# A change to a kernel

A Trainium2 kernel in Tile for eight cores. Each change is traced through the code before it is run; then its result is given, and at the end why.

## The reference

~~~python
import math
import jax, jax.numpy as jnp
from jax import lax
import numpy as np
D_MODEL = 1024
BATCH = 1
SEQ = 256
DEPTH = 2
HEAD_DIM = 64
V_DIM = 2 * HEAD_DIM
ATTN_W = D_MODEL // 2
N_HEADS = ATTN_W // V_DIM
QK_W = N_HEADS * 2 * HEAD_DIM
CONV_W = D_MODEL // 2
CONV_K = 3
N_CONV_GROUPS = 8
D_FF = (((8 * D_MODEL) // 3 + 255) // 256) * 256
NUM_BUCKETS = 32
MAX_EXACT = NUM_BUCKETS // 2
MAX_DISTANCE = 128
Q_BLOCK = 128
NORM_EPS = 1e-6
SUBLN_EPS = 1e-5
COL_SIZES = (QK_W, QK_W, ATTN_W, CONV_W, CONV_W, CONV_W, D_MODEL, D_MODEL)
IN_COLS = sum(COL_SIZES)
kernel_name = "hybrid_diffattn_shortconv_macaron"
def rmsnorm(x, g, eps=NORM_EPS):
    xf = x.astype(jnp.float32)
    y = xf * lax.rsqrt(jnp.mean(xf * xf, axis=-1, keepdims=True) + eps)
    return (y * g.astype(jnp.float32)).astype(x.dtype)
def swiglu(h, w_gate, w_up, w_down):
    return (jax.nn.silu(h @ w_gate) * (h @ w_up)) @ w_down
def t5_causal_bucket(dist):
    n = jnp.maximum(dist, 0)
    is_small = n < MAX_EXACT
    nf = jnp.maximum(n, MAX_EXACT).astype(jnp.float32)
    large = MAX_EXACT + (jnp.log(nf / MAX_EXACT) / math.log(MAX_DISTANCE / MAX_EXACT)
                         * (NUM_BUCKETS - MAX_EXACT)).astype(jnp.int32)
    large = jnp.minimum(large, NUM_BUCKETS - 1)
    return jnp.where(is_small, n, large)
def diff_attention(q1, q2, k1, k2, v, rel_bias, lam):
    T = q1.shape[2]
    n_blocks = T // Q_BLOCK
    k_pos = jnp.arange(T, dtype=jnp.int32)
    def one_block(i):
        start = i * Q_BLOCK
        q1b = lax.dynamic_slice_in_dim(q1, start, Q_BLOCK, axis=2)
        q2b = lax.dynamic_slice_in_dim(q2, start, Q_BLOCK, axis=2)
        q_pos = start + jnp.arange(Q_BLOCK, dtype=jnp.int32)
        dist = q_pos[:, None] - k_pos[None, :]
        bias = jnp.transpose(rel_bias.astype(jnp.float32)[t5_causal_bucket(dist)], (2, 0, 1))
        visible = dist >= 0
        s1 = jnp.einsum('bhqd,bhkd->bhqk', q1b, k1).astype(jnp.float32) + bias
        s2 = jnp.einsum('bhqd,bhkd->bhqk', q2b, k2).astype(jnp.float32) + bias
        p1 = jax.nn.softmax(jnp.where(visible, s1, -jnp.inf), axis=-1)
        p2 = jax.nn.softmax(jnp.where(visible, s2, -jnp.inf), axis=-1)
        p = (p1 - lam * p2).astype(v.dtype)
        return jnp.einsum('bhqk,bhkd->bhqd', p, v)
    out = lax.map(one_block, jnp.arange(n_blocks, dtype=jnp.int32))
    nb, b, h, qb, dv = out.shape
    return jnp.transpose(out, (1, 0, 3, 2, 4)).reshape(b, nb * qb, h, dv)
def causal_depthwise_conv(u, w):
    c = u.shape[-1]
    return lax.conv_general_dilated(
        u, w[:, None, :].astype(u.dtype), window_strides=(1,), padding=[(CONV_K - 1, 0)],
        dimension_numbers=('NWC', 'WIO', 'NWC'), feature_group_count=c)
def setup_float32(seed: int = 0) -> dict:
    key = jax.random.key(0)
    ks = jax.random.split(key, 24)
    nrm = lambda k, shape, fan_in, s=1.0: jax.random.normal(k, shape, jnp.float32) * (s * fan_in ** -0.5)
    gain = lambda k, shape: 1.0 + 0.05 * jax.random.normal(k, shape, jnp.float32)
    return {
        "x": jax.random.normal(ks[0], (BATCH, SEQ, D_MODEL), jnp.float32),
        "norm_ffn1_g": gain(ks[1], (DEPTH, D_MODEL)),
        "ffn1_w_gate": nrm(ks[2], (DEPTH, D_MODEL, D_FF), D_MODEL),
        "ffn1_w_up": nrm(ks[3], (DEPTH, D_MODEL, D_FF), D_MODEL),
        "ffn1_w_down": nrm(ks[4], (DEPTH, D_FF, D_MODEL), D_FF),
        "norm_mix_g": gain(ks[5], (DEPTH, D_MODEL)),
        "w_in": nrm(ks[6], (DEPTH, D_MODEL, IN_COLS), D_MODEL),
        "lambda_q1": 0.1 * jax.random.normal(ks[7], (DEPTH, HEAD_DIM), jnp.float32),
        "lambda_k1": 0.1 * jax.random.normal(ks[8], (DEPTH, HEAD_DIM), jnp.float32),
        "lambda_q2": 0.1 * jax.random.normal(ks[9], (DEPTH, HEAD_DIM), jnp.float32),
        "lambda_k2": 0.1 * jax.random.normal(ks[10], (DEPTH, HEAD_DIM), jnp.float32),
        "subln_g": gain(ks[11], (DEPTH, V_DIM)),
        "rel_bias": 0.5 * jax.random.normal(ks[12], (NUM_BUCKETS, N_HEADS), jnp.float32),
        "conv_w": nrm(ks[13], (DEPTH, CONV_K, CONV_W), CONV_K),
        "w_branch_attn": nrm(ks[14], (DEPTH, ATTN_W, D_MODEL), ATTN_W),
        "w_branch_conv": nrm(ks[15], (DEPTH, CONV_W, D_MODEL), CONV_W),
        "w_out": nrm(ks[16], (DEPTH, D_MODEL, D_MODEL), D_MODEL),
        "norm_ffn2_g": gain(ks[17], (DEPTH, D_MODEL)),
        "ffn2_w_gate": nrm(ks[18], (DEPTH, D_MODEL, D_FF), D_MODEL),
        "ffn2_w_up": nrm(ks[19], (DEPTH, D_MODEL, D_FF), D_MODEL),
        "ffn2_w_down": nrm(ks[20], (DEPTH, D_FF, D_MODEL), D_FF),
        "final_g": gain(ks[21], (D_MODEL,)),
    }
def reference_float32(x, norm_ffn1_g, ffn1_w_gate, ffn1_w_up, ffn1_w_down, norm_mix_g, w_in,
              lambda_q1, lambda_k1, lambda_q2, lambda_k2, subln_g, rel_bias, conv_w,
              w_branch_attn, w_branch_conv, w_out, norm_ffn2_g, ffn2_w_gate, ffn2_w_up,
              ffn2_w_down, final_g):
    B, T, _ = x.shape
    split_idx = list(np.cumsum(COL_SIZES)[:-1])
    q_scale = HEAD_DIM ** -0.5
    for l in range(DEPTH):
        lambda_init = 0.8 - 0.6 * math.exp(-0.3 * l)
        x = x + 0.5 * swiglu(rmsnorm(x, norm_ffn1_g[l]), ffn1_w_gate[l], ffn1_w_up[l], ffn1_w_down[l])
        h = rmsnorm(x, norm_mix_g[l])
        proj = h @ w_in[l]
        q, k, v, c_b, c_c, c_u, g_attn, g_conv = jnp.split(proj, split_idx, axis=-1)
        q = (q * q_scale).reshape(B, T, N_HEADS, 2, HEAD_DIM)
        k = k.reshape(B, T, N_HEADS, 2, HEAD_DIM)
        to_bhtd = lambda a: jnp.transpose(a, (0, 2, 1, 3))
        q1, q2 = to_bhtd(q[..., 0, :]), to_bhtd(q[..., 1, :])
        k1, k2 = to_bhtd(k[..., 0, :]), to_bhtd(k[..., 1, :])
        vh = to_bhtd(v.reshape(B, T, N_HEADS, V_DIM))
        lam = (jnp.exp(jnp.sum(lambda_q1[l].astype(jnp.float32) * lambda_k1[l].astype(jnp.float32)))
               - jnp.exp(jnp.sum(lambda_q2[l].astype(jnp.float32) * lambda_k2[l].astype(jnp.float32)))
               + lambda_init)
        attn = diff_attention(q1, q2, k1, k2, vh, rel_bias, lam)
        attn = rmsnorm(attn, subln_g[l], SUBLN_EPS) * (1.0 - lambda_init)
        y_attn = attn.reshape(B, T, ATTN_W) @ w_branch_attn[l]
        y_conv = (c_b * causal_depthwise_conv(c_c * c_u, conv_w[l])) @ w_branch_conv[l]
        merged = jax.nn.sigmoid(g_attn) * y_attn + jax.nn.sigmoid(g_conv) * y_conv
        x = x + merged @ w_out[l]
        x = x + 0.5 * swiglu(rmsnorm(x, norm_ffn2_g[l]), ffn2_w_gate[l], ffn2_w_up[l], ffn2_w_down[l])
    return rmsnorm(x, final_g)
_drawn_inputs = setup_float32
def setup_float32(seed=0):
    import zlib
    import numpy as np
    out = dict(_drawn_inputs(seed))
    spreads = {}
    factors = {'lambda_q2': 5.733}
    for name, (base, spread) in spreads.items():
        noise = np.random.default_rng([zlib.crc32(name.encode()), seed]).standard_normal(out[name].shape)
        drawn = base * np.exp(spread * noise) if base else spread * noise
        out[name] = __import__('jax').numpy.asarray(drawn.astype(out[name].dtype))
    for name, factor in factors.items():
        out[name] = (out[name] * factor).astype(out[name].dtype)
    return out
def setup_inputs():
    return {k: jnp.asarray(v).astype(jnp.bfloat16) for k, v in setup_float32(0).items()}
def reference(**inputs):
    out = reference_float32(**{k: v.astype(jnp.float32) for k, v in inputs.items()})
    return jax.tree.map(lambda v: v.astype(jnp.bfloat16), out)
~~~

## The kernel

This version passes the check below. Parts that the changes do not touch are left out, as marked.

~~~python
import contextlib
import math
import re
import ml_dtypes
import numpy as np
import concourse.bass as bass
from concourse import mybir
BF = mybir.dt.bfloat16
F32 = mybir.dt.float32
ACT = mybir.ActivationFunctionType
ALU = mybir.AluOpType
AX = mybir.AxisListType
ET = mybir.EngineType
GROUPS = [list(range(8))]
ALL = ("core_a", "core_b", "hbm")
DEPTH = 2
NEG = -30000.0
PEHZ = 1950.0
PASS = 128 / PEHZ
LEAD = 2.5
FILL = 0.5
WSTEP = 256
GSTEP = 1
DQ = 4
GATES = None
TUNE = None
def input_shard_spec():
    spec = {"rel_bias": (None, ("core_a", "core_b")),
            "conv_w": (None, None, ALL), "w_out": (None, ALL, None), "final_g": (ALL,)}
    for n in ("ffn1", "ffn2"):
        spec[n + "_w_gate"] = (None, None, ALL)
        spec[n + "_w_up"] = (None, None, ALL)
        spec[n + "_w_down"] = (None, ALL, None)
    for n in ("norm_mix_g", "norm_ffn2_g"):
        spec[n] = (None, ALL)
    for n in ("w_branch_attn", "w_branch_conv"):
        spec[n] = (None, None, ALL)
    return spec
def bucket(n):
    if n < 16:
        return n
    v = 16 + int(np.float32(np.log(np.float32(n) / np.float32(16))) / np.float32(math.log(8.0)) * np.float32(16))
    return min(v, 31)
class PT:
    def __init__(self, kind):
        self.kind, self.n, self.phys, self.left = "f", {"f": 512, "h": 256, "q": 128}[kind], None, 0
    def __getitem__(self, ix):
        return self.phys[:, 0:self.n][ix]
class Plan:
    LAT = 0.17
    def __init__(self, psum):
        self.ops, self.last_w, self.readers, self.psum, self.lead, self.gates = [], {}, {}, psum, 0.0, {}
    def op(self, eng, dur, fn, r=(), w=(), bias=0.0, lat=0.0, dma=0.0, after=(), t0=0.0, prio=0.0):
        o = dict(i=len(self.ops), eng=eng, dur=dur, fn=fn, bias=bias + self.lead, lat=lat, dma=dma, t0=t0, prio=prio, deps=set(), ps=[], alloc=[])
        key = lambda x: re.sub(r"_\d+$", "", x) if isinstance(x, str) else id(x)
        for x in r:
            k = key(x)
            assert k in self.last_w, x
            o["deps"].add(self.last_w[k])
            self.readers.setdefault(k, []).append(o["i"])
        for x in w:
            k = key(x)
            if k in self.last_w:
                o["deps"].add(self.last_w[k])
            for q in self.readers.get(k, ()):
                o["deps"].add(q)
            if isinstance(x, PT) and k not in self.last_w:
                o["alloc"].append(x)
            self.last_w[k], self.readers[k] = o["i"], []
        for x in list(r) + [x for x in w if x not in r]:
            if isinstance(x, PT):
                o["ps"].append(x)
                x.left += 1
        for a in after:
            o["deps"].add(a)
        o["deps"].discard(o["i"])
        self.ops.append(o)
        return o["i"]
    def sends(self):
        return [o["i"] for o in self.ops if o["eng"] == "POOL" and o["dma"] > 0.3 and o["deps"]]
    def solve(self):
        ops = self.ops
# ... lines 83 to 88 left out
        def full(o):
            return o["dur"] + o["lat"] + o["dma"]
        for o in reversed(ops):
            i = o["i"]
            tail[i] = full(o) + max([tail[j] + (0 if ops[j]["eng"] == o["eng"] == "PE" else self.LAT) for j in succ[i]], default=0.0)
        free = {k: list(v) for k, v in self.psum.items()}
        for o in ops:
# ... lines 96 to 182 left out
def kernel(tc, ins, outs):
# ... lines 184 to 196 left out
    rb_dram = nc.dram_tensor("rb_scratch", [1, 512], BF)
    es = contextlib.ExitStack()
    with es:
        P = es.enter_context(tc.sbuf_pool(name="p", bufs=1))
        PS = es.enter_context(tc.psum_pool(name="ps", bufs=1))
        banks = [PS.tile([128, 512], F32, name=f"bank{i}") for i in range(8)]
# ... lines 203 to 205 left out
        tiles = {}
        def sb(name, shape, dt=F32):
            if name not in tiles:
                tiles[name] = P.tile(shape, dt, name=name)
            return tiles[name]
# ... lines 211 to 224 left out
        def L(*keys):
            return [p for k in keys for p in parts[k]]
        def load(key, o, i, us, issue=0.45, bias=0.0, r=(), big=True, eng="SP", t0=0.0, prio=0.0):
            def fn():
                ins_ = {"SP": nc.sync, "ACT": nc.scalar, "POOL": nc.gpsimd}[eng].dma_start(out=o, in_=i)
                if big:
                    g = gate.get(q)
                    if g is not None:
                        tc.add_manual_dep(ins_.ins, made[g].ins.name,
                                          mybir.DependencyInfo(mybir.DependencyClass.Sync, mybir.DependencyReason.DATA), reason="pace")
                return ins_
# ... lines 236 to 241 left out
        FREE_LOADS = 18
# ... lines 243 to 252 left out
        for l in range(DEPTH):
            for n in ("ffn1", "ffn2"):
# ... lines 255 to 257 left out
                wgu[n, l] = P.tile([128, 8, 704], BF, name=f"wgu_{n}{l}")
                wdn[n, l] = P.tile([128, 3, 1024], BF, name=f"wdn_{n}{l}")
            win[l] = P.tile([128, 8, 832], BF, name=f"win{l}")
            wba[l] = P.tile([128, 4, 128], BF, name=f"wba{l}")
            wbc[l] = P.tile([128, 4, 128], BF, name=f"wbc{l}")
            wo[l] = P.tile([128, 1024], BF, name=f"wo{l}")
        def load_gu(n, l, part, step):
            d = ins[n + ("_w_gate" if part == 0 else "_w_up")][l].rearrange("(k p) n -> p k n", p=128)
            for k in range(0, 8, step):
                load(f"W{n}{l}{part}", wgu[n, l][:, k:k + step, part * 352:part * 352 + 352], d[:, k:k + step, :], 0.275 * step)
        def load_dn(n, l, parts_=2):
            d = ins[n + "_w_down"][l]
            for k in range(2):
                for c in range(0, 1024, 1024 // parts_):
                    load(f"W{n}{l}2", wdn[n, l][:, k, c:c + 1024 // parts_], d[k * 128:k * 128 + 128, c:c + 1024 // parts_], 0.78 / parts_)
            for c in range(0, 1024, 1024 // parts_):
                load(f"W{n}{l}2", wdn[n, l][0:96, 2, c:c + 1024 // parts_], d[256:352, c:c + 1024 // parts_], 0.6 / parts_)
        def load_mix(l):
            t = win[l]
            w = ins["w_in"][l].rearrange("(k p) n -> p k n", p=128)
            cs, cg = pid_s * 64, pid_s * 128
            for key, c0, n, base in (("Wk", 128, 128, hs + 512), ("Wq", 0, 128, hs), ("Wv", 256, 128, hs + 1024),
                                     ("Wc", 384, 64, cs + 2048), ("Wc", 448, 64, cs + 1536), ("Wu", 512, 64, cs + 2560),
                                     ("Wg", 576, 128, cg + 3072), ("Wg", 704, 128, cg + 4096)):
                step = WSTEP // n
                for k in range(0, 8, step):
                    load(f"{key}{l}", t[:, k:k + step, c0:c0 + n], w[:, k:k + step, bass.ds(base, n)], 1.46 * step * n / 1024)
            load(f"Wbc{l}", wbc[l][:], ins["w_branch_conv"][l].rearrange("(q a) n -> q a n", a=4), 0.4)
            wa = ins["w_branch_attn"][l].rearrange("(k p) n -> p k n", p=128)
# ... lines 287 to 294 left out
        A = dict(big=False, eng="ACT", issue=0.7)
        B = dict(big=False, eng="POOL", issue=0.8)
        load("rowsA", rowsA[:], ins["norm_ffn1_g"].rearrange("l (k p) -> (l k) p", p=128), 0.05, **A)
        op("POOL", 0.7, lambda: None, w=("ident.0",), prio=2000.0)
        op("POOL", 2.7, lambda: None, w=("library",), prio=1900.0)
        parts["ident"] = ["ident.0"]
        load("x0", xin[:, 0, :], xd[:, 0, :], 0.8)
# ... lines 302 to 330 left out
            for b in range(2):
                z[l, b] = sb(f"z{l}{b}", [128, 130], BF)
                blank.append(z[l, b])
        def blanks():
            for t in blank:
                nc.gpsimd.memset(t[:], 0.0)
        op("POOL", 1.25, blanks, w=[t.name for t in blank], t0=8.0)
        gT = sb("gT", [128, 16])
        gB = sb("gB", [128, 13])
        g1 = sb("g1", [128, 1])
        pt = PT("q")
        op("PE", 0.1, lambda: nc.tensor.matmul(pt[:, 0:16], rowsA[:], ident[0:16, 0:16], start=True, stop=True), r=L("rowsA", "ident"), w=(pt,), bias=100)
        op("DVE", 0.1, lambda: nc.vector.tensor_copy(gT[:], pt[:, 0:16]), r=(pt,), w=("gT",))
        op("DVE", 0.1, lambda: nc.vector.tensor_copy(g1[:], gT[:, bass.ds(pid_v + 8, 1)]), r=("gT",), w=("g1",), bias=-30, t0=13.0)
        pt2 = PT("q")
        op("PE", 0.1, lambda: nc.tensor.matmul(pt2[:, 0:13], rowsB[:], ident[0:13, 0:13], start=True, stop=True), r=L("rowsB", "ident"), w=(pt2,), t0=11.0)
        op("DVE", 0.1, lambda: nc.vector.tensor_copy(gB[:], pt2[:, 0:13]), r=(pt2,), w=("gB",))
        gh = sb("gh", [128, 2])
        sg = sb("sg", [128, 2])
        def misc():
            nc.vector.tensor_scalar(gh[:], gB[:, 2:4], 0.5, None, op0=ALU.mult)
            for l in range(DEPTH):
                nc.vector.tensor_scalar(sg[:, l:l + 1], gB[:, 5 + l:6 + l], (0.2 + 0.6 * math.exp(-0.3 * l)) * math.sqrt(128), None, op0=ALU.mult)
        op("DVE", 0.3, misc, r=("gB",), w=("gh", "sg"), bias=-20)
        cwd = sb("cwd", [128, DEPTH, 3, 128], BF)
        for l in range(DEPTH):
            for t in range(3):
                op("DVE", 0.14, lambda l=l, t=t, c=7 + 3 * l + t: nc.vector.tensor_scalar(cwd[:, l, t, :], ident[:], gB[:, c:c + 1], None, op0=ALU.mult),
                   r=["gB"] + L("ident"), w=(f"cwd.{l}{t}",), bias=-20, t0=40.0 * l)
        GAIN = [None, gB[:, 0:1], gB[:, 2:3], g1[:], gB[:, 1:2], gB[:, 3:4], gB[:, 4:5]]
        GSC = [None, gB[:, 0:1], gh[:, 0:1], g1[:], gB[:, 1:2], gh[:, 1:2], gB[:, 4:5]]
        rvec = sb("rvec", [1, 512], BF)
        pr = PT("f")
        op("PE", 0.45, lambda: nc.tensor.matmul(pr[0:1, :], rbs[:], ohs, start=True, stop=True), r=L("rbs", "cpk"), w=(pr,), t0=10.5)
        op("ACT", 0.5, lambda: nc.scalar.copy(rvec[:], pr[0:1, :]), r=(pr,), w=("rvec",), bias=-5)
        load("rbd", rb_dram[:], rvec[:], 0.02, r=("rvec",), big=False)
        biasm = []
        for b in range(2):
            nk = 128 * (b + 1)
            t = sb(f"biasm{b}", [128, nk], BF)
            src = rb_dram[0:1, bass.ds(192 - b * 128 - js, 1)]
            src = bass.AP(src.tensor, src.offset, [[0, 2], [1, 64], [1, nk]])
            load(f"biasm{b}", t[:], src, 0.3, r=L("rbd"), big=False)
            biasm.append(t)
        lpr, lsm, lex, nlam, coef = sb("lpr", [1, 4, 64]), sb("lsm", [1, 4]), sb("lex", [1, 4]), sb("nlam", [1, 2]), sb("coef", [128, 2])
        op("DVE", 0.35, lambda: nc.vector.tensor_tensor(lpr[:], lamv[:, 0:2, :, :].rearrange("o a l d -> o (a l) d"),
                                                        lamv[:, 2:4, :, :].rearrange("o a l d -> o (a l) d"), op=ALU.mult), r=L("lamv"), w=("lpr",), bias=-10, t0=14.0)
        op("DVE", 0.35, lambda: nc.vector.tensor_reduce(lsm[:], lpr[:], axis=AX.X, op=ALU.add), r=("lpr",), w=("lsm",), bias=-10)
        op("ACT", 0.1, lambda: nc.scalar.activation(lex[:], lsm[:], ACT.Exp), r=("lsm", "table"), w=("lex",), bias=-10)
        op("DVE", 0.07, lambda: nc.vector.tensor_tensor(nlam[:], lex[:, 2:4], lex[:, 0:2], op=ALU.subtract), r=("lex",), w=("nlam",), bias=-10)
        pl = PT("q")
        op("PE", 0.1, lambda: nc.tensor.matmul(pl[:, 0:2], ones8[0:1, :], nlam[:], start=True, stop=True), r=("nlam",), w=(pl,), bias=-10)
        def coefs():
            for l in range(DEPTH):
                nc.vector.tensor_scalar(coef[:, l:l + 1], pl[:, l:l + 1], -(0.8 - 0.6 * math.exp(-0.3 * l)), None, op0=ALU.add)
            nc.vector.memset(coef[0:64, :], 1.0)
        op("DVE", 0.3, coefs, r=(pl,), w=("coef",), bias=-10)
        shared, sem = [], {}
        def rbuf(shape, dt, name):
            t = P.tile(shape, dt, name=name)
            shared.append(t)
            return t
        def srows(name):
            t = rbuf([128, 128], F32, name)
            nc.vector.memset(t[:], 0.0)
            return t
        XB, SB, RB, MB, CB = {}, {}, {}, {}, {}
        for l in range(DEPTH):
            for b in range(2):
                for s in ("f1", "mx", "f2"):
                    if (s, l) != ("f1", 0):
                        XB[s, l, b] = rbuf([128, 8, 128], BF, f"X{s}{l}{b}")
# ... lines 403 to 406 left out
        for b in range(2):
            XB["fin", 2, b] = rbuf([128, 8, 128], BF, f"Xfin{b}")
            SB["fin", 2, b] = srows(f"Sfin{b}")
        def send(dst, src, src_key, us, bias=0.0, rows=128, **kw):
            def fn():
                s = sem[id(dst)]
                inc = cc.remote_dma_broadcast_einops(dst[0:rows], src, remote_sem=s, **kw)
                cc.wait_inc(s, inc, acquire=[dst[:]])
            op("POOL", 0.08, fn, r=(src_key,), w=(dst.name,), lat=0.75, dma=us, bias=bias)
        nt = nc.tensor
        xres = {}
        ORDER = [("f1", 0), ("mx", 0), ("f2", 0), ("f1", 1), ("mx", 1), ("f2", 1), ("fin", 2)]
        def mm(cols, ps, out_, lhs, rhs, r, step=2, wk=None):
            n = len(lhs)
            base = r
            for k0 in range(0, n, step):
                if wk is not None:
                    ks = parts[wk]
                    r = list(base) + sorted({ks[k * len(ks) // n] for k in range(k0, min(n, k0 + step))})
                def fn(k0=k0):
                    for k in range(k0, min(n, k0 + step)):
                        nt.matmul(out_(), lhs[k], rhs[k], start=(k == 0), stop=(k == n - 1))
                op("PE", min(step, n - k0) * cols / PEHZ, fn, r=r, w=(ps,))
        def rstd(s, l, b, mul):
            key = f"col{b}"
            col, mc = sb(key, [128, 1]), sb(f"mc{b}", [128, 1])
            f = mul ** -2
            if (s, l) == ("f1", 0):
                op("DVE", 0.07, lambda: nc.vector.tensor_scalar(mc[:], mc[:], f / 1024, f * 1e-6, op0=ALU.mult, op1=ALU.add), r=(f"mc{b}",), w=(f"mc{b}",))
            else:
                ps, st = PT("q"), SB[s, l, b]
                op("PE", 0.1, lambda: nt.matmul(ps[:, 0:1], st[:], ones8[:, 0:1], start=True, stop=True), r=(st.name,), w=(ps,))
                op("DVE", 0.07, lambda: nc.vector.tensor_scalar(mc[:], ps[:, 0:1], f / 1024, f * 1e-6, op0=ALU.mult, op1=ALU.add), r=(ps,), w=(f"mc{b}",))
            op("POOL", 0.5, lambda: nc.gpsimd.tensor_tensor(col[:], mc[:], mhalf[:], op=ALU.pow), r=(f"mc{b}",), w=(key,))
            return col, key
        def prescale(step, b):
            xg, xr = sb(f"xg{b}", [128, 128]), xres[b]
            op("ACT", 0.29, lambda: nc.scalar.activation(xg[:], xr[:], ACT.Copy, scale=GAIN[step]),
               r=(xr.name, "gB" if step != 3 else "g1"), w=(f"xg{b}",), bias=-2)
        def reduce_publish(step, b):
            s, l = ORDER[step - 1]
            s2, l2 = ORDER[step]
            scale = 0.5 if s == "mx" else 1.0
            R = RB[s, l, b]
            ps, p2 = PT("q"), PT("q")
            mm(128, ps, lambda: ps[:], [R[:, k, :] for k in range(8)], [ident[:]] * 8, (R.name,), step=8)
            xm, xg, old = sb(f"xm{b}", [128, 128], BF), sb(f"xg{b}", [128, 128]), xres[b]
            nx = sb(f"xres{b}{step % 2}", [128, 128])
            op("DVE", 0.26, lambda: nc.vector.scalar_tensor_tensor(xm[:], ps[:], GSC[step], xg[:], op0=ALU.mult, op1=ALU.add),
               r=(ps, xg.name, "gh"), w=(xm.name,))
            send(XB[s2, l2, b], xm[:], xm.name, 0.73, repeat="R p f -> S p R f")
            op("DVE", 0.2, lambda: nc.vector.scalar_tensor_tensor(nx[:], ps[:], scale, old[:], op0=ALU.mult, op1=ALU.add),
               r=(ps, old.name), w=(nx.name,))
            xres[b] = nx
            sq, st = sb(f"sq{b}", [128, 128], BF), sb(f"st{b}", [1, 128])
            op("ACT", 0.2, lambda: nc.scalar.activation(sq[:], nx[:], ACT.Square), r=(nx.name,), w=(sq.name,))
            op("PE", PASS, lambda: nt.matmul(p2[:], ones_bf[:], sq[:], start=True, stop=True), r=(sq.name,), w=(p2,))
            op("DVE", 0.2, lambda: nc.vector.tensor_copy(st[:], p2[0:1, :]), r=(p2,), w=(st.name,))
            send(SB[s2, l2, b], st[:], st.name, 0.02, rows=8, repeat="R p f -> S (R p) f")
            if step < 6:
                prescale(step + 1, b)
        def out_partial(s, l, b, lhs, rhs, rkeys):
            y = sb(f"y{b}", [128, 8, 128], BF)
            nk = len(lhs)
            banks_ = [(c0, c1, eng, PT("f")) for c0, c1, eng in ((0, 512, "ACT"), (512, 768, "DVE"), (768, 1024, "ACT"))]
            for ks in ([range(nk)] if nk == 1 else [range(nk - 1), range(nk - 1, nk)]):
                for c0, c1, eng, ps in banks_:
                    for k in ks:
                        op("PE", (c1 - c0) / PEHZ, lambda ps=ps, c0=c0, c1=c1, k=k: nt.matmul(
                            ps[:, 0:c1 - c0], lhs[k], rhs(k, c0, c1), start=(k == 0), stop=(k == nk - 1)), r=[rkeys[k]] + rkeys[nk:], w=(ps,))
            for c0, c1, eng, ps in banks_:
                def ev(ps=ps, c0=c0, c1=c1, eng=eng):
                    v = ps[:, 0:c1 - c0].rearrange("p (m t) -> p m t", t=128)
                    return (nc.scalar.copy if eng == "ACT" else nc.vector.tensor_copy)(y[:, c0 // 128:c1 // 128, :], v)
                op(eng, 0.48 if c1 - c0 == 512 else (0.33 if eng == "DVE" else 0.26), ev, r=(ps,), w=(f"y{b}.{c0 // 128}",))
            R = RB[s, l, b]
            def fn():
                sm = sem[id(R)]
                inc = cc.remote_dma_broadcast_einops(R[:], y[:], remote_sem=sm, rearrange="R p S f -> S p R f")
                cc.wait_inc(sm, inc, acquire=[R[:]])
            op("POOL", 0.08, fn, r=[f"y{b}.{m}" for m in (0, 4, 6)], w=(R.name,), lat=0.75, dma=0.73)
        for n_, t_ in ((5, 0.3), (3, 3.0)):
            warm = PT("f")
            def warmup(warm=warm, n_=n_):
                for k in range(n_):
                    nt.matmul(warm[:], ones_bf[:], wmov, start=True, stop=True)
            op("PE", n_ * 0.4, warmup, w=(warm,), t0=t_, bias=50)
        def first_x(b):
            X = sb(f"Xf0{b}", [128, 8, 128], BF)
            mc = sb(f"mc{b}", [128, 1])
            junk = sb(f"y{b}", [128, 8, 128], BF)[:].rearrange("p m t -> p (m t)")
            xb = xin[:, b, :]
            for hf in range(2):
                ps = PT("f")
                def tr(ps=ps, hf=hf):
                    for k in range(4):
                        kk = hf * 4 + k
                        nt.matmul(ps[:, k * 128:(k + 1) * 128], xb[:, kk * 128:(kk + 1) * 128], ident[:], start=True, stop=True)
                def ev(ps=ps, hf=hf):
                    g = gT[:, hf * 4:hf * 4 + 4].unsqueeze(2).to_broadcast([128, 4, 128])
                    nc.vector.tensor_tensor(X[:, hf * 4:hf * 4 + 4, :], ps[:].rearrange("p (k t) -> p k t", k=4), g, op=ALU.mult)
                def ev_act(ps=ps, hf=hf):
                    for k in range(4):
                        nc.scalar.activation(X[:, hf * 4 + k, :], ps[:, k * 128:(k + 1) * 128], ACT.Copy, scale=gT[:, hf * 4 + k:hf * 4 + k + 1])
                op("PE", 0.4, tr, r=L(f"x{b}", "ident"), w=(ps,))
                if b == 0 and hf == 1:
                    op("ACT", 0.85, ev_act, r=(ps, "gT"), w=(f"Xf0{b}.{hf}",), bias=40)
                else:
                    op("DVE", 0.6, ev, r=(ps, "gT"), w=(f"Xf0{b}.{hf}",))
            op("ACT", 1.0, lambda: nc.scalar.activation(junk, xb, ACT.Square, accum_out=mc[:]), r=L(f"x{b}"), w=(f"y{b}.0", f"y{b}.4", f"y{b}.6", f"mc{b}"))
            p2, xr = PT("q"), sb(f"xres{b}0", [128, 128])
            op("PE", 0.1, lambda: nt.matmul(p2[:], xow[:, b, :], ident[:], start=True, stop=True), r=L("xow", "ident"), w=(p2,), t0=9.5)
            op("ACT", 0.2, lambda: nc.scalar.copy(xr[:], p2[:]), r=(p2,), w=(xr.name,))
            xres[b] = xr
            prescale(1, b)
            return X, [f"Xf0{b}.0", f"Xf0{b}.1"]
        def ffn(n, s, l, b):
            if (s, l) == ("f1", 0):
                X, xk = first_x(b)
            else:
                X = XB[s, l, b]
                xk = [X.name]
            w, wd = wgu[n, l], wdn[n, l]
            col, ck = rstd(s, l, b, 0.5)
            pg = PT("f")
            mm(352, pg, lambda: pg[:, 0:352], [X[:, k, :] for k in range(8)], [w[:, k, 0:352] for k in range(8)], xk, step=1, wk=f"W{n}{l}0")
            th, t1, t2 = sb(f"th{b}", [128, 352]), sb(f"t1{b}", [128, 352]), sb(f"t2{b}", [128, 352])
            hid, hT = sb(f"hid{b}", [128, 352], BF), sb(f"hT{b}", [128, 3, 128], BF)
            op("ACT", 0.44, lambda: nc.scalar.activation(th[:], pg[:, 0:352], ACT.Tanh, scale=col[:]), r=(pg, ck, "table"), w=(th.name,))
            op("DVE", 0.37, lambda: nc.vector.tensor_scalar(t1[:], th[:], col[:], col[:], op0=ALU.mult, op1=ALU.add), r=(th.name, ck), w=(t1.name,))
            op("DVE", 0.43, lambda: nc.vector.tensor_tensor(t2[:], pg[:, 0:352], t1[:], op=ALU.mult), r=(pg, t1.name), w=(t2.name,))
            for c, (c0, c1) in enumerate(((0, 128), (128, 256), (256, 352))):
                pu, pt, cn = PT("q"), PT("q"), c1 - c0
                mm(cn, pu, lambda pu=pu, cn=cn: pu[:, 0:cn], [X[:, k, :] for k in range(8)],
                   [w[:, k, 352 + c0:352 + c1] for k in range(8)], xk, step=4, wk=f"W{n}{l}1")
                op("DVE", 0.25, lambda pu=pu, cn=cn, c0=c0, c1=c1: nc.vector.scalar_tensor_tensor(
                    hid[:, c0:c1], pu[:, 0:cn], col[:], t2[:, c0:c1], op0=ALU.mult, op1=ALU.mult), r=(pu, ck, t2.name), w=(f"hid{b}.{c}",))
                op("PE", PASS, lambda pt=pt, cn=cn, c0=c0, c1=c1: nt.matmul(pt[0:cn, :], hid[:, c0:c1], ident[:], start=True, stop=True),
                   r=(f"hid{b}.{c}",), w=(pt,))
                op("ACT", 0.16, lambda pt=pt, cn=cn, c=c: nc.scalar.copy(hT[0:cn, c, :], pt[0:cn, :]), r=(pt,), w=(f"hT{b}.{c}",))
            kp = (128, 128, 96)
            out_partial(s, l, b, [hT[0:kp[k], k, :] for k in range(3)], lambda k, c0, c1: wd[0:kp[k], k, c0:c1],
                        [f"hT{b}.{c}" for c in range(3)] + L(f"W{n}{l}2"))
        def mix(l, b):
            s = "mx"
            X = XB[s, l, b]
            w = win[l]
            xk = [X.name]
            col, ck = rstd(s, l, b, 1.0)
            rdg, row, r2 = sb(f"rdg{b}", [128, 128], BF), sb(f"row{b}", [128, 128]), sb(f"r2{b}", [64, 128])
            prow = PT("q")
            op("ACT", 0.29, lambda: nc.scalar.activation(rdg[:], ident[:], ACT.Copy, scale=col[:]), r=(ck,), w=(rdg.name,))
            op("PE", PASS, lambda: nt.matmul(prow[:], ones_bf[:], rdg[:], start=True, stop=True), r=(rdg.name,), w=(prow,))
            op("ACT", 0.16, lambda: nc.scalar.copy(row[:], prow[:]), r=(prow,), w=(row.name,))
            op("ACT", 0.16, lambda: nc.scalar.activation(r2[:], prow[0:64, :], ACT.Square), r=(prow,), w=(r2.name,), bias=-2)
            def proj(c0, c1, wk, more=()):
                ps = PT("q")
                mm(128, ps, lambda: ps[0:c1 - c0, :], [w[:, k, c0:c1] for k in range(8)], [X[:, k, :] for k in range(8)], xk + L(*more) + (L(wk) if wk[1] == "c" else []), step=4, wk=None if wk[1] == "c" else wk)
                return ps
            pk = proj(128, 256, f"Wk{l}")
            pq = proj(0, 128, f"Wq{l}")
            kT, v = sb(f"kT{l}{b}", [128, 128], BF), sb(f"v{l}{b}", [128, 128], BF)
            op("DVE", 0.2, lambda: nc.vector.tensor_tensor(kT[:], pk[:], row[:], op=ALU.mult), r=(pk, row.name), w=(kT.name,))
            def qs():
                for j in range(2):
                    pr_ = slice(64 * j, 64 * j + 64)
                    nc.vector.scalar_tensor_tensor(qbd[b][pr_, pr_], pq[pr_, bass.ds(jv, 64)], 0.125,
                                                   row[pr_, bass.ds(jv, 64)], op0=ALU.mult, op1=ALU.mult)
            op("DVE", 0.28, qs, r=(pq, row.name), w=(f"qbd{b}",))
            nk = 128 * (b + 1)
            pS = PT("h")
            kts = [tiles[f"kT{l}{t}"] for t in range(b + 1)]
            def scores():
                nt.matmul(pS[:, 0:nk], flip, biasm[b][:], start=True, stop=False)
                for t in range(b + 1):
                    nt.matmul(pS[:, t * 128:(t + 1) * 128], qbd[b][:], kts[t][:], start=False, stop=(t == b))
# ... lines 583 to 585 left out
            op("DVE", 0.2 + 0.13 * b, lambda: nc.vector.tensor_reduce(nmx[:], pS[:, 0:nk], axis=AX.X, op=ALU.max, negate=True), r=(pS,), w=(nmx.name,))
            op("ACT", 0.35 + 0.1 * b, lambda: nc.scalar.activation(pe[:], pS[:, 0:nk], ACT.Exp, bias=nmx[:], accum_out=rs[:]),
               r=(pS, nmx.name, "table"), w=(pe.name, rs.name))
            op("DVE", 0.07, lambda: nc.vector.reciprocal(rc[:], rs[:]), r=(rs.name,), w=(rc.name,))
            op("DVE", 0.21, lambda: nc.vector.tensor_scalar(pn[:], sel, rc[:], coef[:, l:l + 1], op0=ALU.mult, op1=ALU.mult),
               r=[rc.name, "coef"] + L("cpk"), w=(pn.name,))
            pv = PT("q")
            mm(128, pv, lambda: pv[:], [X[:, k, :] for k in range(8)], [w[:, k, 256:384] for k in range(8)], xk + L(f"Wv{l}"), step=4)
            op("ACT", 0.25, lambda: nc.scalar.activation(v[:], pv[:], ACT.Copy, scale=col[:]), r=(pv, ck), w=(v.name,))
            pT, pTs = PT("q"), tiles[f"pTs{b}"]
            def ptr():
                for t in range(b + 1):
                    nt.matmul(pT[:, t * 64:t * 64 + 64], pe[:, t * 128:(t + 1) * 128], pn[:], start=True, stop=True)
            op("PE", 0.05 * (b + 1), ptr, r=[pn.name, pe.name], w=(pT,))
            op("ACT", 0.15, lambda: nc.scalar.copy(pTs[:, :, 0:64], pT[:, 0:64 * (b + 1)].rearrange("p (t q) -> p t q", q=64)), r=(pT,), w=(pTs.name,))
            po, vs = PT("h"), [tiles[f"v{l}{t}"] for t in range(b + 1)]
            def pvmm():
                nt.matmul(po[:, 128:129], ones_bf[:], c8[:], start=True, stop=True)
                for t in range(b + 1):
                    nt.matmul(po[:, 0:128], pTs[:, t, :], vs[t][:], start=(t == 0), stop=(t == b))
# ... lines 606 to 608 left out
            op("ACT", 0.26, lambda: nc.scalar.activation(osq[:], po[:, 0:129], ACT.Square, accum_out=ss[:]), r=(po,), w=(osq.name, ss.name))
            op("ACT", 0.16, lambda: nc.scalar.copy(ob[:], po[:, 0:128]), r=(po,), w=(ob.name,), bias=-0.5)
            op("POOL", 0.5, lambda: nc.gpsimd.tensor_tensor(rst[:], ss[:], mhalf[:], op=ALU.pow), r=(ss.name,), w=(rst.name,))
            op("ACT", 0.24, lambda: nc.scalar.activation(dg[:], ident[:, 0:64], ACT.Copy, scale=rst[:]), r=(rst.name,), w=(dg.name,))
            pa = PT("q")
            op("PE", 0.05, lambda: nt.matmul(pa[:, 0:64], ob[:], dg[:], start=True, stop=True), r=(ob.name, dg.name), w=(pa,))
            op("ACT", 0.2, lambda: nc.scalar.activation(am[:], pa[:, 0:64], ACT.Copy, scale=sg[:, l:l + 1]), r=(pa, "sg"), w=(am.name,))
            send(MB[l, b], am[:], am.name, 0.36, repeat="R p f -> S p R f")
            pc = proj(384, 512, f"Wc{l}")
            pu = proj(448, 576, f"Wu{l}", [f"Wc{l}"])
            zt = z[l, b]
            tcc, tcb, cv, cm = sb(f"tcc{b}", [128, 128]), sb(f"tcb{b}", [64, 128]), None, sb(f"cm{b}", [64, 128], BF)
            op("DVE", 0.2, lambda: nc.vector.tensor_tensor(tcc[64:128, :], pc[0:64, :], r2[:], op=ALU.mult), r=(pc, r2.name), w=(tcc.name,))
            op("DVE", 0.2, lambda: nc.vector.tensor_tensor(tcb[:], pc[64:128, :], row[64:128, :], op=ALU.mult), r=(pc, row.name), w=(tcb.name,))
            op("DVE", 0.2, lambda: nc.vector.tensor_tensor(zt[0:64, 2:130], pu[64:128, :], tcc[64:128, :], op=ALU.mult), r=(pu, tcc.name), w=(zt.name,))
            zk = [zt.name]
            if b == 0:
                op("DVE", 0.07, lambda: nc.vector.tensor_copy(z[l, 1][0:64, 0:2], zt[0:64, 128:130]), r=(zt.name,), w=(f"zc{l}",), bias=-5)
# ... lines 627 to 629 left out
            def conv():
                for t in range(3):
                    nt.matmul(pcv[:], cwd[:, l, t, :], zt[:, t:t + 128], start=(t == 0), stop=(t == 2))
            op("PE", 3 * PASS, conv, r=zk + [f"cwd.{l}{t}" for t in range(3)], w=(pcv,))
            op("DVE", 0.2, lambda: nc.vector.tensor_tensor(cm[:], pcv[0:64, :], tcb[:], op=ALU.mult), r=(pcv, tcb.name), w=(cm.name,))
# ... lines 635 to 640 left out
            op("DVE", 0.34, lambda: nc.vector.tensor_tensor(gg[:], pg[:].rearrange("p (m t) -> p m t", m=2),
                                                            row[:].unsqueeze(1).to_broadcast([128, 2, 128]), op=ALU.mult), r=(pg, row.name), w=(gg.name,))
            op("ACT", 0.31, lambda: nc.scalar.activation(gt[:], gg[:], ACT.Tanh, scale=0.5), r=(gg.name, "table"), w=(gt.name,))
            pyc, pya = PT("q"), PT("q")
            C, M_ = CB[l, b], MB[l, b]
            M = M_[:].rearrange("p (h j) q -> p h (j q)", j=2)
# ... lines 647 to 649 left out
            op("DVE", 0.2, lambda: nc.vector.scalar_tensor_tensor(mc_[:], gt[:, 1, :], 1.0, pyc[:], op0=ALU.add, op1=ALU.mult), r=(gt.name, pyc), w=(mc_.name,))
            op("DVE", 0.2, lambda: nc.vector.scalar_tensor_tensor(ma[:], gt[:, 0, :], 1.0, pya[:], op0=ALU.add, op1=ALU.mult), r=(gt.name, pya), w=(ma.name,))
            op("DVE", 0.2, lambda: nc.vector.tensor_tensor(mg[:], ma[:], mc_[:], op=ALU.add), r=(ma.name, mc_.name), w=(mg.name,))
            out_partial(s, l, b, [mg[:]], lambda k, c0, c1: wo[l][:, c0:c1], [mg.name] + L(f"Wo{l}"))
        def finish(b):
            X = XB["fin", 2, b]
# ... lines 656 to 659 left out
                def tr(ps=ps, hf=hf):
                    for k in range(4):
                        nt.matmul(ps[:, k * 128:(k + 1) * 128], X[:, hf * 4 + k, :], ident[:], start=True, stop=True)
# ... lines 663 to 667 left out
                    op("DVE", 0.6, lambda ps=ps, sl=sl: nc.vector.tensor_scalar(ot[:, sl], ps[:], col[:], None, op0=ALU.mult), r=(ps, ck), w=(f"ot{b}.{hf}",))
                q, e = ("SP", nc.sync) if hf == 0 else ("ACT", nc.scalar)
                op(q, 0.4, lambda sl=sl, e=e: e.dma_start(out=out[0, b * 128:(b + 1) * 128, sl], in_=ot[:, sl]), r=(f"ot{b}.{hf}",), w=(f"out{b}{hf}",), lat=1.5, dma=0.4)
        NEXT = [("ffn2", 0), ("ffn1", 1), ("mix", 1), ("ffn2", 1)]
        for step, (s, l) in enumerate(ORDER[:-1]):
# ... lines 673 to 719 left out
~~~

## The check

Each version is built for the chip and then run in the instruction-level simulator with its race detector on. The run must end, and the outputs must be finite and agree with the reference within bounds. A version can fail by a data race, a semaphore race, a deadlock, NaN or inf, wrong values, a read of memory that it has not written, or a refusal by the build. The simulator fills memory that was never written with NaN and refuses most reads of bytes that still belong to an earlier tile. Tile gives a tile its slot at its first write; tiles of one tag take their slots in the order in which the code first writes them, while other ready work may be reordered; a deadlock over slots is found when the kernel is built.

## Change 1, to the kernel above

~~~diff
--- before.py
+++ after.py
@@ -22,8 +22,54 @@
 WSTEP = 256
 GSTEP = 1
 DQ = 4
-GATES = None
-TUNE = None
+GATES = [
+    0, 0, 0, 0, 0, 0, 0, 0, 0, 0, 0, 0, 0, 0, 0, 0, 0, 0, 0, 0, 0, 0, 0, 1,
+    1, 1, 1, 1, 2, 3, 3, 3, 3, 3, 3, 3, 3, 4, 4, 4, 4, 5, 5, 5, 6, 6, 6, 6,
+    6, 6, 6, 6, 7, 7, 7, 10, 10, 10, 10, 10, 10, 10, 10, 10, 11, 11, 11, 11, 11, 12, 12, 12,
+    12, 12, 12, 12, 12, 12, 12, 13, 13, 14, 14, 14, 14, 15, 15, 15, 15, 15, 15, 15, 15, 15, 15, 16,
+    16, 16, 16, 16, 16, 16, 16, 16, 16, 16, 18, 18, 19, 19, 19, 19, 19, 20, 21, 21, 21, 21, 21, 21,
+    21, 21, 22, 22, 22, 22, 22, 22, 23, 24, 25, 25, 25, 26, 27, 27, 28, 28, 28, 28, 28, 28,
+]
+TUNE = [
+    -64.77, -10.07, 0, 0, 0, 0, 0, 0, 0, 0, 0, 0, 0, 0, 0, 0, 0, 0, -53.89, -17.86, 62.71, -102.26, -169.76, -40.31,
+    -206.07, 0, 0, 0, 0, 0, 0, 0, 0, 0, 0, 0, 0, 0, 0, 0, 0, 0, 0, 0, 0, 0, 0, 0,
+    0, 0, 0, 0, 0, 0, 0, 0, 81.52, 63.5, -41.36, -31, -11.06, 2.28, -27.76, 35.77, 55.95, 164.99, -58.98, 14.39, -13.26, 6.03, -27.25, -2.99,
+    -30.34, -3.55, -55.15, -104.86, -126.28, -23.4, -41.8, -75.45, -86.66, 23.05, -3.7, 0, 0, 0, 0, 0, 0, 0, 0, 0, 0, 0, 0, 0,
+    0, 0, 0, 0, 0, 0, 0, 0, 0, -104.33, -251.73, -37.27, -123.97, -173.02, -112.31, -124.88, -120.2, -74.8, -61.63, -89.55, -58.88, -72.54, 25.19, 17.95,
+    80.75, 122.5, 75.88, 40.5, 59.67, -12.07, -55.08, -53.65, -2.12, -28.47, 35.82, -85.03, -14.63, 136.43, -42.65, 153.85, -1.88, -57.06, -68.92, 10.56, -78.33, -67.03, -60.6, 39.8,
+    11.3, 55.74, 62.66, 11.19, -38.42, -14.05, 2.53, -143.18, -56.7, -85.29, -31.06, 7.05, -34.85, -52.13, -75.17, -55.28, -70.35, -11.19, -10.06, -119.47, -146.67, -1.58, -131.91, -165.28,
+    -85.03, 90.41, 12.78, -3.54, 47.72, -46.6, 19.96, -36.2, -87.07, -22.82, 60.24, -90.02, -2.78, -77.75, -38.12, 17.03, -46.2, -117.36, -12.3, -28.88, -0.43, -127.42, -77.81, 83.47,
+    19.81, 45.23, -21.34, -49.72, -24.87, -86.66, 26.5, 20.05, -213.31, -231.14, -125.16, -84.7, -72.63, -19.94, -85.64, 10.37, -73.54, 65.09, -18.59, 15.63, 82.74, -94.36, 65.02, 183.12,
+    22.5, 17.98, 94.63, -82.08, 128.28, 0, 0, 0, 0, 0, 0, 0, 0, 0, 0, 0, 0, 0, 0, 0, 0, 0, 0, 0,
+    0, 0, 0, 145.14, 94.62, 82.12, 166.33, 158.35, 88.94, 99.85, 69.69, 56.62, 94.05, 74.75, 1.23, 57.11, 114.77, 26.56, 200.37, 99.65, 88.34, 59, 154.42, 77.59,
+    133.26, 122.99, 32.49, -25.76, 117.17, 41.06, 105.78, 35.68, -54.66, -148.64, 34.71, 103.79, -69.54, 44.76, 12.57, 39.93, 25.29, 73.47, 17.41, 53.09, -55.26, 214.2, -25.62, 142.03,
+    25.32, 264.43, 70.46, -52.61, 169.14, 61.01, -41.23, 143.12, -18.46, 16.92, 95.43, -44.16, -13.96, 61.69, 105.94, -25.3, 36.05, 1.64, -40.98, 4.16, 77.05, 13.2, -89.31, 135.77,
+    69.44, 54.14, 174.08, -51.51, 66.39, -3.41, -1.46, -45.98, -32.78, -16.47, -97.74, 21.33, -2.72, 72.11, 163.24, 111.7, -16.56, 33.44, -20.09, -134.3, 48.18, 0.57, 67.78, 1,
+    78.97, 31.3, 82.97, 107.67, -33.57, 50.4, 27.18, -159.74, -231.35, -114.82, -182.94, 94.48, 71.52, -1.73, 45.52, 44.42, -152.42, -194.09, -113.42, -168.2, -181.25, -16.4, 18.16, -180.69,
+    -0.24, -50.17, -6.31, -84.15, 33.08, -62.23, -46.76, -87.77, -61.44, 92.33, 139.52, -63.64, -78.04, 72.01, 84.86, -9.87, 4.96, -3.58, 46.3, -61.42, 0, 0, 0, 0,
+    0, 0, 0, 0, 0, 0, 0, 0, 0, 0, 0, 0, 0, 0, 0, 0, 0, 0, 0, 0, 0, 0, 0, 0,
+    0, 0, 0, 25.01, 154.47, 26.75, -65.28, -142.95, -65.91, -36.58, -97.67, 72.11, -15.37, 64.58, 34.85, -46.05, -144.38, 22.26, -93.81, -57.02, -34.28, -63.51, 85.46, 28.27,
+    27.5, -33.1, -79.91, 53.81, 41.63, -108.66, -15.53, -90.69, -141.14, -47.5, -35.02, -81.19, -25.48, 60.22, -49.56, 149, 48.14, -33.46, 165.81, 2.87, 27.3, 41.85, 35.91, 26.82,
+    108.48, -113.11, 104.31, 122.82, -52.15, -36.26, 122.79, -70.16, -119.67, -82.36, 75.3, 36.1, -83.12, 45.04, -7.53, -36.01, -26.08, 39.85, -111.22, -45.61, -127.9, 39.52, 47.8, -125.5,
+    -41.32, -148.15, -248.54, -209.25, -121.53, -175.45, -41.49, 130.18, 45.9, -105.72, 97.25, -133.01, 71.4, -206.02, -88.43, -14.29, -32.73, -9.27, -1.6, 16.9, -72.66, -142.96, 16.77, -74.78,
+    -139.65, -107.17, -81.25, -41.01, 83.63, -57.09, -35.46, -51.9, 92.15, 0, 0, 0, 0, 0, 0, 0, 0, 0, 0, 0, 0, 0, 0, 0,
+    0, 0, 0, 0, 0, 0, 0, 26.06, -128.09, -52.07, 26.2, -8.4, 75.16, 105.61, 55.87, 60.86, 57.52, 115.5, 117.12, 108.04, -60.51, 31.94, 21.2, 99.74,
+    -12.66, -14.83, 141.35, -0.15, 87.32, 74.89, 21.04, 93.58, 211.8, 33.1, 81.93, 219.84, 222.14, 74.42, -22.67, -52.66, -107.92, -86.66, -34.19, -94.1, -87.22, 40.73, -126.38, 0.23,
+    1.33, 219.26, -29.2, -30.01, -4.11, 44.06, -18.6, -21.94, 67.56, -55.15, -61.51, 71.48, 41.15, -85.91, 176.96, 45.46, 19.66, 119.81, 70.34, 62.97, 99.66, 58.82, 36.8, -60.36,
+    53.4, 6.45, 49.76, -38.94, -2.46, -69.83, -120.36, -113.8, 42.27, 1.85, -50.24, -40.03, 24.91, -20.41, 59.81, -61.53, -27.99, -1.51, 43.45, 31.66, -58.86, -50.07, 46.78, 49.55,
+    -2.03, -25.21, 133.67, 117.67, -42.95, -27.05, 0.01, -52.43, -0.45, 39.47, 28.04, -95.28, 203.15, 62.9, 14.21, -4.69, 105.49, 38.16, 81.71, 211.57, 46.75, 79.79, 90.1, 67.91,
+    118.16, 77.72, 159.51, 111.7, 70.13, 167.45, 50.46, -36.25, 96.1, 120.47, 100.2, 183.09, 13.99, -64.57, 10.94, -25.49, -42.55, -88, -21.59, -38.36, -110.73, -103.82, -10.43, 10.22,
+    -4.36, -196.6, -58.52, -82.14, -75.42, -166.38, 64.01, -163.11, -177.05, -100.18, -40.93, -14.3, 43.18, 18.54, -59.89, -79.45, -120.96, -81.73, 123.48, -12.87, 38.66, 143.65, 144.19, 220.71,
+    22.53, -66.04, -71.63, 17.02, 0.07, 37.92, -42.09, -40.64, -83.28, -10.75, 179.17, -1.3, 19.27, -110.61, 65.43, 19.93, 8.51, -142.34, -55.99, -143.21, 6.26, 92.97, 62.83, 79.04,
+    56.72, 38.31, -3.5, 18.15, -104.61, -200.29, -84.72, -27.3, 21.46, 12.57, -19.53, -21.41, 56.58, -75.72, 148.57, -13.2, 0.3, -95.88, -235.98, -128.14, 29.75, -134.73, -80.24, -151.35,
+    -81.06, -221.1, -178.41, -313.36, -201.86, -51.76, -53.18, 22.58, -88.59, -153.23, -42.19, 42.04, -96.37, 154.7, 37.14, 3.77, 54.47, 80.79, 57.6, -104.64, -136.41, 18.07, -84.48, 15.61,
+    44, 30.45, -62.14, -33.64, -90.84, -179.13, -31.22, 28.85, 78.35, 73.18, 115.1, 153.04, 75.1, 141.73, -40.59, 25.18, -32.63, 40.21, -74.78, -197.48, -18.73, -105.19, -160.49, -33.29,
+    -104.82, -124.2, -9.62, 19.37, -177.72, -157.23, -108.99, -63.93, -92.07, -118.55, -72.25, 20.51, 45.57, -39.81, -14.57, 41.07, -69.51, 119.49, 86.13, -8.01, -65.48, -37.81, 18.93, -45.91,
+    -220.04, -67.63, -133.23, -18.47, -22.65, -79.64, 122.93, 15.58, 21.57, 53.03, 18.28, -23.67, 20.31, -63.64, -70.98, -68.74, 7.34, -77.96, -11.24, -88.95, 35.86, -24.06, 47.21, -63.01,
+    131.77, 78.56, -53.08, -98.89, 81.64, -42.33, 36.84, 15.86, -56.09, 24.49, -0.21, -54.8, -80.1, -44.44, -27.97, -42.44, 127.24, -17.23, -71.75, 2.22, -122.16, -87.62, 68.95, 58.14,
+    12.13, 74.22, -38.14, -100.74, -4.74, -102.72, -98.17, -35.81, -12.88, 54.12, 103.54, 53.96, -131.27, -20.51, -35.76, 68.23, 31.66, 211.28, -4.09, 162.79, 135.02, 155.32, 119.57, 164.24,
+    142.98, -58.03, 67.09, -15.14,
+]
 def input_shard_spec():
     spec = {"rel_bias": (None, ("core_a", "core_b")),
             "conv_w": (None, None, ALL), "w_out": (None, ALL, None), "final_g": (ALL,)}
@@ -352,6 +398,7 @@
             for l in range(DEPTH):
                 nc.vector.tensor_scalar(sg[:, l:l + 1], gB[:, 5 + l:6 + l], (0.2 + 0.6 * math.exp(-0.3 * l)) * math.sqrt(128), None, op0=ALU.mult)
         op("DVE", 0.3, misc, r=("gB",), w=("gh", "sg"), bias=-20)
+        op("DVE", 0.07, lambda: None, r=("g1",), w=("g1d",), bias=-30)
         cwd = sb("cwd", [128, DEPTH, 3, 128], BF)
         for l in range(DEPTH):
             for t in range(3):
@@ -441,7 +488,7 @@
             return col, key
         def prescale(step, b):
             xg, xr = sb(f"xg{b}", [128, 128]), xres[b]
-            op("ACT", 0.29, lambda: nc.scalar.activation(xg[:], xr[:], ACT.Copy, scale=GAIN[step]),
+            op("POOL", 0.41, lambda: nc.gpsimd.tensor_scalar(xg[:], xr[:], GAIN[step], None, op0=ALU.mult),
                r=(xr.name, "gB" if step != 3 else "g1"), w=(f"xg{b}",), bias=-2)
         def reduce_publish(step, b):
             s, l = ORDER[step - 1]
@@ -453,7 +500,7 @@
             xm, xg, old = sb(f"xm{b}", [128, 128], BF), sb(f"xg{b}", [128, 128]), xres[b]
             nx = sb(f"xres{b}{step % 2}", [128, 128])
             op("DVE", 0.26, lambda: nc.vector.scalar_tensor_tensor(xm[:], ps[:], GSC[step], xg[:], op0=ALU.mult, op1=ALU.add),
-               r=(ps, xg.name, "gh"), w=(xm.name,))
+               r=(ps, xg.name, "gh", "g1d"), w=(xm.name,))
             send(XB[s2, l2, b], xm[:], xm.name, 0.73, repeat="R p f -> S p R f")
             op("DVE", 0.2, lambda: nc.vector.scalar_tensor_tensor(nx[:], ps[:], scale, old[:], op0=ALU.mult, op1=ALU.add),
                r=(ps, old.name), w=(nx.name,))
@@ -528,19 +575,20 @@
                 xk = [X.name]
             w, wd = wgu[n, l], wdn[n, l]
             col, ck = rstd(s, l, b, 0.5)
+            mc, r2c = tiles[f"mc{b}"], sb(f"r2c{b}", [128, 1])
+            op("DVE", 0.07, lambda: nc.vector.reciprocal(r2c[:], mc[:]), r=(f"mc{b}",), w=(f"r2c{b}",))
             pg = PT("f")
             mm(352, pg, lambda: pg[:, 0:352], [X[:, k, :] for k in range(8)], [w[:, k, 0:352] for k in range(8)], xk, step=1, wk=f"W{n}{l}0")
-            th, t1, t2 = sb(f"th{b}", [128, 352]), sb(f"t1{b}", [128, 352]), sb(f"t2{b}", [128, 352])
+            th, t2 = sb(f"th{b}", [128, 352]), sb(f"t2{b}", [128, 352])
             hid, hT = sb(f"hid{b}", [128, 352], BF), sb(f"hT{b}", [128, 3, 128], BF)
             op("ACT", 0.44, lambda: nc.scalar.activation(th[:], pg[:, 0:352], ACT.Tanh, scale=col[:]), r=(pg, ck, "table"), w=(th.name,))
-            op("DVE", 0.37, lambda: nc.vector.tensor_scalar(t1[:], th[:], col[:], col[:], op0=ALU.mult, op1=ALU.add), r=(th.name, ck), w=(t1.name,))
-            op("DVE", 0.43, lambda: nc.vector.tensor_tensor(t2[:], pg[:, 0:352], t1[:], op=ALU.mult), r=(pg, t1.name), w=(t2.name,))
+            op("DVE", 0.43, lambda: nc.vector.scalar_tensor_tensor(t2[:], th[:], 1.0, pg[:, 0:352], op0=ALU.add, op1=ALU.mult), r=(pg, th.name), w=(t2.name,))
             for c, (c0, c1) in enumerate(((0, 128), (128, 256), (256, 352))):
                 pu, pt, cn = PT("q"), PT("q"), c1 - c0
                 mm(cn, pu, lambda pu=pu, cn=cn: pu[:, 0:cn], [X[:, k, :] for k in range(8)],
                    [w[:, k, 352 + c0:352 + c1] for k in range(8)], xk, step=4, wk=f"W{n}{l}1")
                 op("DVE", 0.25, lambda pu=pu, cn=cn, c0=c0, c1=c1: nc.vector.scalar_tensor_tensor(
-                    hid[:, c0:c1], pu[:, 0:cn], col[:], t2[:, c0:c1], op0=ALU.mult, op1=ALU.mult), r=(pu, ck, t2.name), w=(f"hid{b}.{c}",))
+                    hid[:, c0:c1], pu[:, 0:cn], r2c[:], t2[:, c0:c1], op0=ALU.mult, op1=ALU.mult), r=(pu, f"r2c{b}", t2.name), w=(f"hid{b}.{c}",))
                 op("PE", PASS, lambda pt=pt, cn=cn, c0=c0, c1=c1: nt.matmul(pt[0:cn, :], hid[:, c0:c1], ident[:], start=True, stop=True),
                    r=(f"hid{b}.{c}",), w=(pt,))
                 op("ACT", 0.16, lambda pt=pt, cn=cn, c=c: nc.scalar.copy(hT[0:cn, c, :], pt[0:cn, :]), r=(pt,), w=(f"hT{b}.{c}",))
~~~

### Trace

1. Hunks in order.
 - `GATES` becomes a list of 142 integers from 0 to 28, and `TUNE` becomes a long list of floats. They touch pacing and priorities only.
 - A DVE op with `lambda: None` reads key `g1` and writes key `g1d`.
 - `prescale` moves from ACT `activation(Copy, scale=...)` to `nc.gpsimd.tensor_scalar`; it reads `xres` and `GAIN[step]`, and writes `xg{b}`.
 - The `xm` op in `reduce_publish` gains read key `"g1d"`.
 - `ffn` adds `r2c{b}` [128,1], drops `t1{b}` and its op, rewrites `t2` as a `scalar_tensor_tensor`, and uses `r2c` instead of `col` in `hid`.

2. GATES: can a load wait on something that needs that load? The visible consumer is `g = gate.get(q)` followed by `tc.add_manual_dep(ins_.ins, made[g].ins.name, ...)`. How entries map to loads and to `sends()`, and where the order is built, is in left-out lines of `load`, `solve` and the tail of the kernel.
 The index range can be checked. `sends()` keeps POOL ops with `dma > 0.3` and deps. `out_partial` gives 6 steps × 2 = 12, the `XB` sends give 12, and the `MB` sends (0.36) give 4, so 28 are printed. `CB` sends are not printed. Values up to 28 fit a one-based count over 28, and any `CB` sends would only raise the total.
 The values never decrease, so later loads wait on later sends. The first 23 are 0, and `FREE_LOADS = 18` stands besides. With step 1, two calls of `load_gu` make 8 + 8 loads, plus the down loads: 6 with two parts, 12 with four. Whether entry 0 means no gate or the first send cannot be read. No printed line shows a cycle.

3. TUNE: can reordering break data order? The dependencies come from `deps` built by keys in `op`, and Tile tracks real accesses in the emitted order. A schedule that honours `deps` therefore keeps every declared pair. What remains is whether each changed read is declared. The length against the op count cannot be formed, but the diff adds one `g1d` op, and each `ffn` call adds one op and removes one.

4. `g1d`: `r=("g1",)` needs `g1` in `last_w`. The op `tensor_copy(g1[:], gT...)` has `w=("g1",)` and appears earlier in program order, so the assert holds. An empty function has precedents in `op("POOL", 0.7, lambda: None, w=("ident.0",))`, and `blanks` also returns None. It is on DVE, so `sends()` cannot pick it. `reduce_publish` runs after setup, so `"g1d"` exists there. The key also covers `GSC[3] = g1[:]`, which `xm` reads at step 3.

5. `prescale` on POOL: legal operands? `xr` is `xres{b}..`, fp32 SBUF [128,128]. `GAIN[step]` is `gB[:, c:c+1]` or `g1[:]`, both [128,1] SBUF fp32. `xg` is SBUF fp32. No PSUM is named, so the rule that GpSimd cannot touch PSUM, which the Trainium skill states, is kept. `copy(xr[:], p2[:])` moves the PSUM value out first. A Pool tensor_scalar with a per-partition scalar is an ordinary elementwise form; Pool already runs `tensor_tensor` with `pow` here.
 Same value? ACT Copy with scale gave xr × gain; mult gives the same.

6. `prescale` ordering by trips.
 - Step 1, b=0: `first_x` writes `xres00` on ACT, and `prescale(1, 0)` declares `xr.name` and `gB`, so it runs after both. `xm` at step 1 declares `xg.name` as a read.
 - After that, `nx` is `xres01`, and `prescale(2, 0)` writes `xg0` again. Its `w` collects the reader `xm`, so the overwrite waits for it.
 - Step 3: the read key is `"g1"`.
 - Step 5: `nx` is `xres01` again; the earlier readers of that buffer (prescale 2, `old` at step 2, and others) are declared, so the write follows them. At step 6, `step < 6` is false and no prescale follows.
 Closure binding: `xg`, `xr` and `step` are locals of each call.

7. POOL neighbours: could prescale now block behind a send? `send` issues `remote_dma_broadcast_einops` and `cc.wait_inc` from POOL ops. If POOL itself waited for receipts, prescale would sit in the queue, but it feeds only the `xm` of the next step, which comes after those receipts anyway. `xm` of step n needs prescale(n), whose inputs are `nx` of step n-1 and gains, never a later send. Each core runs the same program order, so no cross-core inversion appears.
 Two consecutive Pool instructions: the Trainium skill warns that Q7 cores are not ordered against each other. Here the `pow` op and prescale work lane by lane on their own partitions, and Tile places semaphores besides. DVE two-port contention costs time only.

8. `ffn`: does the algebra agree? `rstd(s, l, b, 0.5)` has f = 4, so `mc` = 4(ms + eps) and `col` = r/2. Old: hid = pu · col · pg · col(1 + th) = 0.25 r² pg pu (1 + th). New: `t2` = (th + 1)·pg, and `r2c` = 1/mc = 0.25 r², so hid = pu · 0.25 r² · (1 + th) · pg. Equal. No overflow arises: `mc` is positive by the eps term.

9. `r2c` reading `mc`: which value? `rstd` adds the op writing `mc{b}` (in place for f1, 0) before returning, and then the reciprocal declares `r=(f"mc{b}",)`. For f1, 0 the raw `accum_out` is written first, then scaled, then read, because `last_w` is the scaling op. `tiles[f"mc{b}"]` exists, since `rstd` called `sb`. The next `rstd`, including the one in `mix`, writes `mc{b}` and collects the reciprocal as a reader. `hid` reads `f"r2c{b}"`; the next half-layer's reciprocal waits for all three `hid` ops. `"r2c0"` does not collide with `mix`'s `r2{b}`, named `r20`, nor does the `_\d+$` strip touch it.

10. New DVE operands: `t2` takes `th` from SBUF and `pg` from PSUM, one PSUM tensor, within the limit. `hid` takes `pu` from PSUM, `t2` and a pointer scalar in SBUF. All start at partition 0. `pg` readers: ACT tanh, then DVE through `th.name`, so the same bank is not read together. `pg` still counts both readers by `r=(pg, th.name)`, so its bank is released after `t2`.

11. Removal of `t1`: it carried the wait on `th` and `ck`. `t2` now names `th.name` directly, and `hid` no longer uses `col`. Tanh still names `ck`. Space falls by 2 × 1408 bytes and gains two one-column tiles. No printed line reads `t1` elsewhere.

12. Weighing: algebra, keys, operand placement and buffer reuse all close. The riskiest new access is the POOL write of `xg{b}` against the earlier `xm` read, closed by `w=(f"xg{b}",)` together with `xg.name` in the reads of `xm`. What stays open is the gate table, whose mapping is unprinted; a mismatch there could appear as a build error. The forecast is a pass.

Verdict before the run: it passes the check (chance of passing: 85 in 100).

### Result

The version passed the check.

## Why change 1 passed

A near version gave wrong values:

~~~text
AssertionError: relative error 4.901866e-01 > 2e-2
assert 0.4901866196113363 < 0.02
~~~

From that version to this one:

~~~diff
--- before.py
+++ after.py
@@ -393,13 +393,11 @@
         op("DVE", 0.1, lambda: nc.vector.tensor_copy(gB[:], pt2[:, 0:13]), r=(pt2,), w=("gB",))
         gh = sb("gh", [128, 2])
-        gd, g1d = sb("gd", [128, 13]), sb("g1d", [128, 1])
         sg = sb("sg", [128, 2])
         def misc():
             nc.vector.tensor_scalar(gh[:], gB[:, 2:4], 0.5, None, op0=ALU.mult)
-            nc.vector.tensor_scalar(gd[:], gB[:], 2.0, None, op0=ALU.mult)
             for l in range(DEPTH):
                 nc.vector.tensor_scalar(sg[:, l:l + 1], gB[:, 5 + l:6 + l], (0.2 + 0.6 * math.exp(-0.3 * l)) * math.sqrt(128), None, op0=ALU.mult)
         op("DVE", 0.3, misc, r=("gB",), w=("gh", "sg"), bias=-20)
-        op("DVE", 0.07, lambda: nc.vector.tensor_scalar(g1d[:], g1[:], 2.0, None, op0=ALU.mult), r=("g1",), w=("g1d",), bias=-30)
+        op("DVE", 0.07, lambda: None, r=("g1",), w=("g1d",), bias=-30)
         cwd = sb("cwd", [128, DEPTH, 3, 128], BF)
         for l in range(DEPTH):
@@ -408,5 +406,5 @@
                    r=["gB"] + L("ident"), w=(f"cwd.{l}{t}",), bias=-20, t0=40.0 * l)
         GAIN = [None, gB[:, 0:1], gB[:, 2:3], g1[:], gB[:, 1:2], gB[:, 3:4], gB[:, 4:5]]
-        GSC = [None, gd[:, 0:1], gh[:, 0:1], g1d[:], gd[:, 1:2], gh[:, 1:2], gd[:, 4:5]]
+        GSC = [None, gB[:, 0:1], gh[:, 0:1], g1[:], gB[:, 1:2], gh[:, 1:2], gB[:, 4:5]]
         rvec = sb("rvec", [1, 512], BF)
         pr = PT("f")
@@ -496,5 +494,5 @@
             s, l = ORDER[step - 1]
             s2, l2 = ORDER[step]
-            scale = 0.5 if s == "mx" else 2.0
+            scale = 0.5 if s == "mx" else 1.0
             R = RB[s, l, b]
             ps, p2 = PT("q"), PT("q")
~~~

The change most easily breaks in the half factor of the FFN.

In `rstd(s, l, b, 0.5)`, `f = mul ** -2` is 4. `mc` is therefore 4(mean square + eps), and `r2c = 1/mc` is 0.25 r², with r the reciprocal root mean square. The new `t2` is `(th + 1) * pg`, so `hid` is 0.25 r² · pu · pg · (1 + th).

The reference's silu(gate) · up is 0.5 r² · pg · pu · (1 + th). `hid` thus already holds the reference's residual factor 0.5. The old code gave the same product through `col` twice. The added FFN result must then enter with weight one: `scale = 0.5 if s == "mx" else 1.0`, and the plain gains `gB` and `g1` in `GSC`.

The near version multiplied by two in both places: `gd`, the doubled `g1d`, and `else 2.0`. No `ffn` line differs between the two, so each FFN contribution there came out doubled, both in the published `xm` and in the kept `nx`. The run reported "relative error 4.901866e-01 > 2e-2". The message names no line, but these are the only lines that differ.

In the passing version the `g1d` op is empty: it leaves an ordering key, and at step 3 `xm` reads `g1` itself. The rule comes from the code and the reference.

The trace in hindsight. The forecast was right. Step 8 decided it: with f = 4, the old and new `hid` are both 0.25 r² · pu · pg · (1 + th), and the change leaves `scale` as it was. Step 4 closed the empty `g1d` op.



Step 2 rested on left-out lines for the gate mapping. The pass settles that doubt for the simulator: the build found no cycle and the run ended. The length of `TUNE`, left open in step 3, did no harm in this run. A run on the chip: not run.

To carry over. When a change regroups the factors of a product across ops, follow the constant from the normalising scale through to the residual add, and check that the total equals the reference's factor exactly once.
